# A change to a kernel

A Trainium2 kernel in Tile. Each change is traced through the code before it is run; then its result is given, and at the end why.

## The inputs

From the reference program:

~~~python
D_MODEL = 1024
BATCH = 1
SEQ = 256
DEPTH = 2
GRID_W = 64
CTX_LEN = 256
N_MIXERS = 4
Q_BLOCK = 128
ROPE_BASE = 10000.0
EPS = 1e-6
ADA_CHUNKS = 6
RET_HEADS = 4
RET_DK = D_MODEL // RET_HEADS
RET_DV = 2 * RET_DK
RET_CHUNK = 128
DIFF_HEADS = 8
DIFF_DH = D_MODEL // (2 * DIFF_HEADS)
DIFF_DV = 2 * DIFF_DH
NA_HEADS = 16
NA_DH = D_MODEL // NA_HEADS
NA_WIN_H = 8
NA_WIN_W = 16
MLA_HEADS = 16
MLA_Q_RANK = 256
MLA_KV_RANK = 128
MLA_NOPE = 64
MLA_ROPE = 32
MLA_V = 64
MLA_QK = MLA_NOPE + MLA_ROPE
FFN_HIDDEN = -(-8 * D_MODEL // (3 * 256)) * 256
HEAD_DIM = 64
ROT_DIM = HEAD_DIM // 4
ROPE_THETA = 500000.0
A_Q_HEADS = 8
A_KV_HEADS = 2
A_WINDOW = 128
B_GROUPS = ((128, 1), (512, 4), (2048, 16))
N_B_GROUPS = 3
B_HEADS_PER_GROUP = 4
D_FF = 4 * D_MODEL
PLE_DIM = 256
N_BRANCHES = 2
LN_EPS = 1e-5
DEEPNORM_ALPHA = (2 * DEPTH) ** 0.25
DEEPNORM_BETA = (8 * DEPTH) ** -0.25
A_Q_W = A_Q_HEADS * HEAD_DIM
A_KV_W = A_KV_HEADS * HEAD_DIM
B_W = B_HEADS * HEAD_DIM
def setup_inputs(seed=0):
    out = dict(first_inputs(seed))
    for name, value in second_inputs(seed + 1).items():
        if name != "x":
            out[name + "_2"] = value
    return out
def setup_inputs(seed=0):
    import zlib
    import numpy as np
    out = dict(_drawn_inputs(seed))
    spreads = {}
    factors = {'ret_norm_g': 8.0,
     'diff_q_norm_g': 8.0,
     'diff_k_norm_g': 8.0,
     'diff_lambda': 8.0,
     'diff_subln_g': 28.014,
     'b_gate_2': 8.0,
     'a_sink_2': 59.026,
     'w_branch_a_2': 3.319,
     'w_branch_b_2': 4.367,
     'b_ple_gate_2': 5.841}
    for name, (base, spread) in spreads.items():
        noise = np.random.default_rng([zlib.crc32(name.encode()), seed]).standard_normal(out[name].shape)
        drawn = base * np.exp(spread * noise) if base else spread * noise
        out[name] = __import__('jax').numpy.asarray(drawn.astype(out[name].dtype))
    for name, factor in factors.items():
        out[name] = (out[name] * factor).astype(out[name].dtype)
    return out
~~~

## The kernel

This version passes the check below. Parts that the changes do not touch are left out, as marked.

~~~python
import math
from contextlib import ExitStack
import concourse.bass as bass
import concourse.tile as tile
from concourse import bass_isa, mybir
from concourse._compat import with_exitstack
F32 = mybir.dt.float32
F32R = mybir.dt.float32r
BF16 = mybir.dt.bfloat16
AF = mybir.ActivationFunctionType
OP = mybir.AluOpType
AX = mybir.AxisListType
PSUM = bass.MemoryType.PSUM
D = 1024
RMS_EPS = 1e-6
LN_EPS = 1e-5
ALPHA = 4.0 ** 0.25
FFN = 2816
DFF = 4096
LAMBDA_INIT = 0.8 - 0.6 * math.exp(-0.3)
class Act:
    def __init__(self, hi, lo):
        self.hi, self.lo = hi, lo
@with_exitstack
def tile_blocks(ctx: ExitStack, tc: tile.TileContext, a, out, stop=None):
    nc = tc.nc
    pe, act, dve, pool = nc.tensor, nc.scalar, nc.vector, nc.gpsimd
    wp = ctx.enter_context(tc.tile_pool(name="weights", bufs=1))
    st = ctx.enter_context(tc.tile_pool(name="state", bufs=1))
    tp = ctx.enter_context(tc.tile_pool(name="temps", bufs=1))
    dr = ctx.enter_context(tc.tile_pool(name="dram", bufs=1, space=bass.MemoryType.DRAM))
    pp = ctx.enter_context(tc.tile_pool(name="psum", bufs=4, space=PSUM))
    SIZES = {"C0": 1024, "C1": 512, "P8": 2048, "P4": 1024, "D4": 1024, "G0": 1024, "G1": 1024}
# ... lines 34 to 37 left out
    def slot(tag, dt=F32R):
        return st.tile([128, SIZES[tag]], dt, tag=tag, name=tag)
    def t2(dt=F32):
        return tp.tile([128, 512], dt, tag="t2", name="t2", bufs=4)
    def tiny(n):
        if n > 8:
            return tp.tile([128, 16], F32, tag="tw", name="tw", bufs=2)[:, 0:n]
        return tp.tile([128, 8], F32, tag="ti", name="ti", bufs=20)[:, 0:n]
    def acc(rows=128, cols=512):
        return pp.tile([128, 512], F32, tag="acc", name="acc")[:rows, :cols]
    def sc(rows=128, cols=512):
        return pp.tile([128, 512], F32, tag="sc", name="sc", bufs=2)[:rows, :cols]
    def tr(cols=512):
        return pp.tile([128, 512], F32, tag="tr", name="tr", bufs=2)[:, :cols]
    def ta():
        return tp.tile([128, 512], F32, tag="ta", name="ta", bufs=4)
    def f(ap):
        return ap.bitcast(F32)
    def mm3(ps, lh, ll, rh, rl, start, stop):
        pe.matmul(ps, lh, rl, start=start, stop=False)
        pe.matmul(ps, lh, rh, start=False, stop=False)
        pe.matmul(ps, ll, rh, start=False, stop=stop)
    mhalf = st.tile([128, 8], F32, name="mhalf")
    pool.memset(mhalf, -0.5)
    act.activation(tiny(8), mhalf, AF.Tanh)
    cst = st.tile([128, 192], F32, name="cst")
    act.dma_start(cst, a["cst"])
    vec = st.tile([128, 224], F32, name="vec")
    nc.sync.dma_start(vec, a["vec"])
    row = st.tile([128, 280], F32, name="row")
    ident = cst[:, 0:128]
# ... lines 69 to 71 left out
    adab = vec[:, 16:112].rearrange("p (l c k) -> p l c k", l=2, c=6)
# ... lines 73 to 75 left out
    decay, qg, kg = row[:, 0:8], row[:, 8:72], row[:, 72:136]
    subg, sink = row[:, 136:264], row[:, 264:280]
# ... lines 78 to 85 left out
    def warm(n):
        z = slot("P4", F32)
        dve.memset(z[:, 0:512], 0.0)
        p = pp.tile([128, 512], F32, tag="acc", name="acc")
        for i in range(n):
            pe.matmul(p, z[:, 0:128], z[:, 0:512], start=True, stop=True)
    warm(5)
    def rsqrt(src, n, scale, eps):
        v = tiny(8)[:, :n]
        dve.tensor_scalar(v, src, scale, eps, op0=OP.mult, op1=OP.add)
        r = tiny(8)[:, :n]
        pool.tensor_tensor(r, v, mhalf[:, :n], op=OP.pow)
        return r
    def split(src, hi, lo):
        act.activation(hi, src, AF.Copy)
        dve.tensor_sub(lo, src, f(hi))
    def raw_units(src, kc, n):
        step = 1024 // n
        for k0 in range(0, kc, step):
            kk = min(step, kc - k0)
            r = wp.tile([128, 1024], F32, tag="raw", name="raw", bufs=3)[:, :kk * n]
            piece = src[:, k0:k0 + kk]
            if len(piece.shape) == 4:
                rv = r.rearrange("p (k s n) -> p k s n", k=kk, s=piece.shape[2])
                for i in range(piece.shape[2]):
                    nc.sync.dma_start(rv[:, :, i], piece[:, :, i])
            else:
                nc.sync.dma_start(r.rearrange("p (k n) -> p k n", n=n), piece)
            yield k0, kk, r
    bg, pace = [], [0.0, 120]
    def background(name, rate, jobs):
        bg.extend((name, rate, j) for j in jobs)
    def step():
        while bg:
            try:
                with tc.high_priority(offset=-pace[1]):
                    next(bg[0][2])
                return
            except StopIteration:
                bg.pop(0)
    def require(name):
        while any(b[0] == name for b in bg):
            step()
    def split_unit(r, n):
        h = wp.tile([128, 1024], F32R, tag="wh", name="wh", bufs=4)[:, :n]
        l = wp.tile([128, 1024], F32R, tag="wl", name="wl", bufs=4)[:, :n]
        split(r, h, l)
        return h, l
    def units(src, kc, n):
        for k0, kk, r in raw_units(src, kc, n):
            pace[0] = pace[0] + bg[0][1] if bg else 0.0
            while pace[0] >= 1:
                pace[0] -= 1
                step()
            h, l = split_unit(r, kk * n)
            hv, lv = h.rearrange("p (k n) -> p k n", n=n), l.rearrange("p (k n) -> p k n", n=n)
            yield k0, kk, hv, lv
    def rows_view(w):
        return w.rearrange("(k p) n -> p k n", p=128)
    def proj_tok(src, kc, tiles, n=512, t_outer=0):
        ps = [acc(cols=n) for _ in tiles]
        held = []
        for k0, kk, h, l in units(src, kc, n):
# ... lines 149 to 160 left out
    def run(g):
        r = None
        for r in g:
            pass
        return r
    def proj_feat(src, kc, n, x, t0, t1):
        ps = [acc(cols=t1 - t0) for _ in range(n // 128)]
        for k0, kk, h, l in units(src, kc, n):
            for i, p in enumerate(ps):
                for k in range(kk):
                    kg_ = k0 + k
                    w = slice(i * 128, (i + 1) * 128)
                    xh, xl = x.hi(kg_, t0, t1), x.lo(kg_, t0, t1)
                    mm3(p, h[:, k, w], l[:, k, w], xh, xl, kg_ == 0, kg_ == kc - 1)
        return ps
# ... lines 176 to 189 left out
    def ln_stats(xt):
        bs = tiny(12).rearrange("p (a b) -> p a b", a=2)
        for hf in range(2):
            dve.bn_stats(bs[:, hf], xt[:, hf * 512:(hf + 1) * 512])
        mv = tiny(2)
        dve.bn_aggr(mv, bs)
        return mv[:, 0:1], rsqrt(mv[:, 1:2], 1, 1.0, LN_EPS)
    def ln_rows(xt):
        mean, r = ln_stats(xt)
        nb = tiny(1)
        dve.scalar_tensor_tensor(nb, mean, -1.0, r, op0=OP.mult, op1=OP.mult)
        x0, x1 = xt[:, 0:512], xt[:, 512:1024]
        act.activation(x1, x1, AF.Identity, scale=r, bias=nb)
        dve.tensor_scalar(x0, x0, mean, r, op0=OP.subtract, op1=OP.mult)
        return [x0, x1]
    def turn(xn, c):
        ps = tr()
        for i in range(2):
            for t in range(2):
                o = ((c + i) % 4) * 128
                pe.transpose(ps[:, i * 256 + t * 128:i * 256 + t * 128 + 128], xn[t][(c + i) // 4][:, o:o + 128], ident)
        return ps.rearrange("p (c t) -> p c t", c=2)
    def affine(src, c, hi, lo, sc, sh):
        v = t2().rearrange("p (c t) -> p c t", c=2)
        act.activation(v[:, 0], src[:, 0], AF.Identity, scale=sc(c), bias=sh(c))
        dve.tensor_scalar(v[:, 1], src[:, 1], sc(c + 1), sh(c + 1), op0=OP.mult, op1=OP.add)
        split(v, hi, lo)
# ... lines 217 to 230 left out
    def proj_last(src, kc, tiles, epi, feat):
        ps = [[acc(), acc()] for _ in tiles] if len(tiles) == 2 else None
        assert ps or kc == 4
        def cols(k0, k1, n):
            return units(src[:, k0:k1, n * 512:(n + 1) * 512], k1 - k0, 512)
# ... lines 236 to 241 left out
        held = [list(cols(kc - 4, kc, n)) for n in range(2)]
        for t, (x, t0) in enumerate(tiles):
# ... lines 244 to 251 left out
            epi(t, p)
    def act256(hi, lo):
        hv, lv = hi.rearrange("p (c t) -> p c t", t=256), lo.rearrange("p (c t) -> p c t", t=256)
        x = Act(lambda k, a_, b_: hv[:, k, a_:b_], lambda k, a_, b_: lv[:, k, a_:b_])
        x.hv, x.lv = hv, lv
        x.quad = lambda k, col, hi: (hv if hi else lv)[:, k:k + 4, col:col + 128]
        return x
    def to_feat(s, hi, lo):
        pt = tr()
        for i in range(4):
            pe.transpose(pt[:, i * 128:(i + 1) * 128], s[:, i * 128:(i + 1) * 128], ident)
        split(pt.rearrange("p (c t) -> p c t", c=4), hi, lo)
    mods = [st.tile([128, 6, 8, 2], F32, name=f"mods{l}") for l in range(2)]
    tc_ = tiny(16)
    act.activation(tc_, cT, AF.Tanh, scale=0.5)
    sT = st.tile([128, 16], F32, name="sT")
    dve.scalar_tensor_tensor(sT, tc_, 1.0, cT, op0=OP.add, op1=OP.mult)
    dve.tensor_scalar(sT, sT, 0.5, None, op0=OP.mult)
    sTv = sT.rearrange("p (k s) -> p k s", s=2)
    sTh, sTl = [st.tile([128, 16], F32R, name=n_) for n_ in ("sTh", "sTl")]
    split(sT, sTh, sTl)
    sThv, sTlv = [t.rearrange("p (k s) -> p k s", s=2) for t in (sTh, sTl)]
    def ada_load(q):
        w = []
        for c in range(2):
            t = slot((("A2", "A3"), ("A4", "A5"), ("A6", "P8"), ("A2", "A3"))[q][c], F32).rearrange("p (k n) -> p k n", k=8)
            for k in (0, 4):
                nc.sync.dma_start(t[:, k:k + 4], rows_view(a["ada_w"][0])[:, k:k + 4, c * D + q * 256:c * D + q * 256 + 256])
            w.append(t)
        return w
    def ada_first(q, w):
        for c in range(2):
            ps = sc(rows=2, cols=256)
            for k0 in (0, 4):
                h, l = split_unit(w[c][:, k0:k0 + 4].rearrange("p k n -> p (k n)"), 1024)
                hv, lv = [t.rearrange("p (k n) -> p k n", n=256) for t in (h, l)]
                for k in range(4):
                    mm3(ps, sThv[:, k0 + k], sTlv[:, k0 + k], hv[:, k], lv[:, k], k0 + k == 0, k0 + k == 7)
            s = t2()[0:2, 0:256]
            act.activation(s, ps, AF.Copy)
            pt = tr(cols=4).rearrange("p (k s) -> p k s", s=2)
            for k in range(2):
                pe.transpose(pt[:, k], s[:, k * 128:(k + 1) * 128], ident[0:2, 0:2])
            dve.scalar_tensor_tensor(mods[0][:, c, q * 2:q * 2 + 2], pt, float(c),
                                     adab[:, 0, c, q * 2:q * 2 + 2].unsqueeze(2).to_broadcast([128, 2, 2]),
                                     op0=OP.add, op1=OP.add)
    def ada_cols(l, c, n, streams, gates=None, scratch=None):
        ac = [tp.tile([128, 256], F32, tag="ad", name="ad", bufs=2) for _ in streams]
        lo = c * D + n * 256
        if gates:
            for s in streams:
                nc.sync.dma_start(gates[s][:, n * 256:(n + 1) * 256], a["ada_b"][l, lo:lo + 256].partition_broadcast(128))
        for k0 in range(0, 8, 2):
            r = wp.tile([128, 512], F32, tag="rb", name="rb", bufs=2)
            rv = r.rearrange("p (k n) -> p k n", n=256)
            nc.sync.dma_start(rv, rows_view(a["ada_w"][l])[:, k0:k0 + 2, lo:lo + 256])
            for k in range(2):
                for s in streams:
                    w = sTv[:, k0 + k, s:s + 1]
                    if k0 + k == 0:
                        dve.tensor_scalar(ac[s], rv[:, k], w, None, op0=OP.mult)
                    else:
                        dve.scalar_tensor_tensor(ac[s], rv[:, k], w, ac[s], op0=OP.mult, op1=OP.add)
            yield
        for s in streams:
            rt = tp.tile([128, 256], F32, tag="ar", name="ar", bufs=1)
            pool.partition_all_reduce(rt, ac[s], 128, bass_isa.ReduceOp.add)
            if scratch is not None:
                nc.sync.dma_start(scratch[:, n * 256:(n + 1) * 256], rt[0:1])
                continue
            if gates:
                g = gates[s][:, n * 256:(n + 1) * 256]
                dve.tensor_add(g, g, rt)
                continue
            rv = rt.rearrange("p (k n) -> p k n", n=128)
            dve.tensor_tensor(rv, rv, ident.unsqueeze(1).to_broadcast([128, 2, 128]), op=OP.mult)
            m = tp.tile([128, 2], F32, tag="tb", name="tb", bufs=2)
            dve.tensor_reduce(m, rv, AX.X, OP.add)
            dve.scalar_tensor_tensor(mods[l][:, c, n * 2:n * 2 + 2, s], m, 1.0 if c in (1, 4) else 0.0,
                                     adab[:, l, c, n * 2:n * 2 + 2], op0=OP.add, op1=OP.add)
    def mod_fns(l, c, s):
        return (lambda k: mods[l][:, c + 1, k, s:s + 1]), (lambda k: mods[l][:, c, k, s:s + 1])
    def modulator(l, c, xs, acts):
        norm = {}
        def epi(t):
            norm[t] = rms_rows(xs[t])
        def feat(t):
            x, col, s = acts(t)
            feat_tile(norm[t], col, x, *mod_fns(l, c, s))
        return epi, feat
    def gated(xt, ps, gate, n):
        cs = slice(n * 512, (n + 1) * 512)
        t = t2()
        dve.tensor_tensor(t, ps, gate[:, cs], op=OP.mult)
        dve.tensor_add(xt[:, cs], xt[:, cs], t)
    ropeR_c = cb0[:, 0:512].rearrange("p (t d) -> p t d", t=2)
    ropeR_s = cb0[:, 512:1024].rearrange("p (t d) -> p t d", t=2)
    def act512(hh, hl):
        hv, lv = [[t.rearrange("p (c t) -> p c t", t=512) for t in ts] for ts in (hh, hl)]
        x = Act(lambda k, p, q: hv[k // 4][:, k % 4, p:q], lambda k, p, q: lv[k // 4][:, k % 4, p:q])
        x.pair = lambda k, col, hi: (hv if hi else lv)[k // 4][:, k % 4:k % 4 + 2, col:col + 256]
        x.quad = lambda k, col, hi: (hv if hi else lv)[k // 4][:, 0:4, col:col + 128]
        return x
# ... lines 355 to 384 left out
    log_gamma = st.tile([128, 8], F32, name="log_gamma")
    dve.tensor_scalar(log_gamma, decay, 0.0, None, op0=OP.min)
    dve.scalar_tensor_tensor(log_gamma, lg_p, -2.0, log_gamma, op0=OP.mult, op1=OP.add)
    ret_gh = st.tile([128, 16], F32, name="ret_gh")
    dve.tensor_scalar(ret_gh, ret_g, 0.5, None, op0=OP.mult)
    lg256, lg_neg = [st.tile([128, 8], F32, name=n_) for n_ in ("lg256", "lg_neg")]
    dve.tensor_scalar(lg256, log_gamma, 256.0, None, op0=OP.mult)
    dve.tensor_scalar(lg_neg, log_gamma, -1.0, None, op0=OP.mult)
    def mod_first(q):
        for s in range(2):
            sc, sh = mod_fns(0, 0, s)
            for k in (2 * q,):
                affine(xT[s][:, k:k + 2], k, h0.pair(k, s * 256, True), h0.pair(k, s * 256, False), sc, sh)
# ... lines 398 to 401 left out
    def ret_qk_src(h):
        return wqk[:, :, :, h * 256:(h + 1) * 256]
    def ret_decay(h):
        dt = slot("D4", F32).rearrange("p (j i) -> p j i", j=2)
        lf, lb = log_gamma[:, h:h + 1], log_gamma[:, 4 + h:5 + h]
        v2 = lambda t: t.rearrange("p (j i) -> p j i", j=2)
        u, v = t2(), t2()
        act.activation(u, cb1, AF.Exp, scale=lf, bias=lg256[:, h:h + 1])
        act.activation(v, cb1, AF.Exp, scale=lg_neg[:, 4 + h:5 + h], bias=lg256[:, 4 + h:5 + h])
        dve.tensor_tensor(dt[:, :, 0:256], v2(u), v2(v), op=OP.add)
        u, v = t2(), t2()
        dve.tensor_scalar(u, cb1, 0.0, lf, op0=OP.max, op1=OP.mult)
        dve.tensor_scalar(v, cb1, 0.0, lg_neg[:, 4 + h:5 + h], op0=OP.min, op1=OP.mult)
        dve.tensor_add(u, u, v)
        act.activation(dt[:, :, 256:512], v2(u), AF.Exp)
        for j in range(2):
            dg = dt[:, j, 256 + j * 128:384 + j * 128]
            dve.tensor_add(dg, dg, ident)
        return dt
# ... lines 421 to 439 left out
    def ret_in(h, g=None):
        qk, qkl = slot("A0"), slot("A1")
        qkv, qklv = [t.rearrange("p (c t) -> p c t", t=512) for t in (qk, qkl)]
        ret_qk(g or proj_tok(ret_qk_src(h), 8, tok4), qkv, qklv)
        vh, vl = [slot(t).rearrange("p (t d) -> p t d", t=4) for t in ("A2", "A3")]
        ps = run(proj_tok(wr[:, :, 2048 + h * 512:2560 + h * 512], 8, tok4))
        for t in range(4):
            split(ps[t], vh[:, t], vl[:, t])
        return qkv, qklv, vh, vl
# ... lines 449 to 463 left out
    def ret_gate(h):
        sg = slot("A6", F32).rearrange("p (c t) -> p c t", c=4)
        ps = proj_feat(wr[:, :, 4096 + h * 512:4608 + h * 512], 8, 512, h0, 0, 512)
        for c in range(4):
            th = t2()
            act.activation(th, ps[c], AF.Tanh, scale=0.5)
            dve.scalar_tensor_tensor(th, th, 1.0, ps[c], op0=OP.add, op1=OP.mult)
            act.activation(sg[:, c], th, AF.Copy, scale=ret_gh[:, h * 4 + c:h * 4 + c + 1])
        return sg
    def ret_av(loc, cro, vh, vl, sg, place):
# ... lines 474 to 505 left out
        return Act(lambda k, p, q: zv[:, k, p:q], lambda k, p, q: zlv[:, k, p:q])
    def ret_out(h, z, gates):
        xs = x_lat + x_ctx
        for n in range(2):
            src = wro[:, h * 4:h * 4 + 4, n * 512:(n + 1) * 512]
            ps = run(proj_tok(src, 4, [(z, t * 128) for t in range(4)]))
            for t in range(4):
                gated(xs[t], ps[t], gates[t // 2], n)
    first = proj_tok(ret_qk_src(0), 8, tok4)
    ada_first(0, w_first[0])
    for q in range(4):
# ... lines 517 to 520 left out
        mod_first(q)
        next(first)
        if q == 1:
            nc.sync.dma_start(cb1, a["ret_cst"][:, 0:512])
            nc.sync.dma_start(cb0, a["ret_cst"][:, 512:1536])
    gates = [slot("G0", F32), slot("G1", F32)]
    background("gate", 1, [ada_cols(0, 2, n, (0, 1), gates) for n in range(4)])
    background("ffn", 0.8, [ada_cols(0, c, n, (0, 1)) for c in (3, 4) for n in range(4)])
    pend = None
    for h in range(4):
        dt = ret_decay(h)
        qk, qkl, vh, vl = ret_in(h, first if h == 0 else None)
        loc, cro = ret_scores(qk, qkl, dt)
        if pend:
            require("gate")
        if pend and h < 3:
            ret_out(h - 1, pend, gates)
        sg = ret_gate(h)
        z = ret_av(loc, cro, vh, vl, sg, ("A0", "A1") if h == 3 else ("A4", "A5"))
        if h == 3:
            ret_out(2, pend, gates)
        pend = z
    require("ffn")
    x_all = x_lat + x_ctx
    h1 = act512([slot("H0"), slot("H1")], [slot("H2"), slot("H3")])
    epi, feat = modulator(0, 3, x_all, lambda t: (h1, t, t // 2))
    def gated_all(xs, gates, epi):
        def f_(t, ps):
            for n in range(2):
                gated(xs[t], ps[n], gates[t // 2], n)
            epi(t)
        return f_
    proj_last(wro[:, 12:16], 4, [(pend, t * 128) for t in range(4)], gated_all(x_all, gates, epi), feat)
    feat(3)
    def done(name, xs):
        if stop != name:
            return False
        for t, x in enumerate(xs):
            nc.sync.dma_start(out[t * 128:(t + 1) * 128], x)
        return True
    if done("ret", x_all):
        return
    def swiglu(l, x, ntok, cols, places, xs, gates, first_split, ends):
        w1, w2 = rows_view(a["ffn_w_in"][l]), rows_view(a["ffn_w_out"][l])
        per = 2048 // ntok
        nt = ntok // 128
        for part, (c0, c1) in enumerate(cols):
            hid = [None] * (c1 - c0)
            for c in range(c0, c1, 2):
                spans = [(0, ntok)]
                if first_split and c < 2 * first_split:
                    spans = [(0, ntok // 2), (ntok // 2, ntok)]
                if (c - c0) % per == 0:
                    th, tl = [slot(p).rearrange("p (c t) -> p c t", t=ntok) for p in places[(c - c0) // per]]
                held = [[(k0, kk, h, lo) for k0, kk, h, lo in units(w1[:, :, o + c * 128:o + c * 128 + 256], 8, 256)]
                        for o in (0, FFN)]
                for s in range(2):
                    i = (c - c0) % per + s
                    hid[c - c0 + s] = (th, tl, i)
                for p, q in spans:
                    ps = [[acc(cols=q - p) for _ in range(2)] for _ in range(2)]
                    for g in range(2):
                        for k0, kk, h, lo in held[g]:
                            for s in range(2):
                                w = slice(s * 128, s * 128 + 128)
                                for k in range(kk):
                                    mm3(ps[g][s], h[:, k, w], lo[:, k, w], x.hi(k0 + k, p, q), x.lo(k0 + k, p, q),
                                        k0 + k == 0, k0 + k == 7)
                    for s in range(2):
                        i = (c - c0) % per + s
                        u = t2()[:, 0:q - p]
                        act.activation(u, ps[0][s], AF.Tanh, scale=0.5)
                        dve.scalar_tensor_tensor(u, u, 1.0, ps[0][s], op0=OP.add, op1=OP.mult)
                        dve.scalar_tensor_tensor(u, u, 0.5, ps[1][s], op0=OP.mult, op1=OP.mult)
                        split(u, th[:, i, p:q], tl[:, i, p:q])
            require("gate")
            hx = Act(lambda k, p, q, hid=hid: hid[k][0][:, hid[k][2], p:q], lambda k, p, q, hid=hid: hid[k][1][:, hid[k][2], p:q])
            tiles = [(hx, t * 128) for t in range(nt)]
            last = part == len(cols) - 1
            if not last or nt > 2:
                c1_ = c1 - 4 if last else c1
                for n in range(2):
                    ps = run(proj_tok(w2[:, c0:c1_, n * 512:(n + 1) * 512], c1_ - c0, tiles))
                    for t in range(nt):
                        gated(xs[t], ps[t], gates[t // 2], n)
            if last:
                if nt > 2:
                    k_ = c1 - c0 - 4
                    hx = Act(lambda k, p, q, hx=hx: hx.hi(k + k_, p, q), lambda k, p, q, hx=hx: hx.lo(k + k_, p, q))
                    tiles, c0 = [(hx, t * 128) for t in range(nt)], c1 - 4
                epi, feat = ends()
                proj_last(w2[:, c0:c1], c1 - c0, tiles, gated_all(xs, gates, epi), feat)
                return feat
    gates = [slot("G0", F32), slot("G1", F32)]
    scratch = dr.tile([1, D], F32, name="gate_row")
    background("gate", 1, [ada_cols(0, 5, n, (0, 1), gates) for n in range(4)])
    background("mods", 1.3, [ada_cols(1, c, n, (0, 1)) for c in (0, 1) for n in range(4)])
    background("mods", 1.3, [ada_cols(1, 2, n, (0,), scratch=scratch) for n in range(4)])
    background("mods", 1.3, [ada_cols(1, c, n, (0,)) for c in (3, 4) for n in range(4)])
    hl1, hc1 = [None] * 2
    def l1_in():
        nonlocal hl1, hc1
        require("mods")
        hl1, hc1 = act256(slot("H0"), slot("H1")), act256(slot("H2"), slot("H3"))
        return modulator(1, 0, x_all, lambda t: ((hl1, hc1)[t // 2], t % 2, t // 2))
    feat = swiglu(0, h1, 512, [(0, 12), (12, 22)], [("A0", "A1"), ("A2", "A3"), ("A4", "A5")], x_all, gates, 1, l1_in)
    if done("L0", x_all):
        return
    lamv = tp.tile([128, 256], F32, tag="ad", name="ad", bufs=2)[:, 0:256]
    pool.dma_start(lamv, a["lam"].partition_broadcast(128))
    ropeD = tp.tile([128, 256], F32, tag="ar", name="ar", bufs=1)[:, 0:256]
    pool.dma_start(ropeD, a["diff_cst"])
    ropeD_c, ropeD_s = [ropeD[:, i * 128:(i + 1) * 128].rearrange("p (t d) -> p t d", t=2) for i in range(2)]
    prod = tp.tile([128, 256], F32, tag="ad", name="ad", bufs=2)[:, 0:128].rearrange("p (a d) -> p a d", a=2)
    lv = lamv.rearrange("p (a b d) -> p a b d", a=2, b=2)
    dve.tensor_tensor(prod, lv[:, :, 0], lv[:, :, 1], op=OP.mult)
    lsum = tiny(2)
    dve.tensor_reduce(lsum, prod, AX.X, OP.add)
    lexp = tiny(2)
    act.activation(lexp, lsum, AF.Exp)
    nlam = st.tile([128, 1], F32, name="nlam")
    dve.tensor_sub(nlam, lexp[:, 1:2], lexp[:, 0:1])
    dve.tensor_scalar(nlam, nlam, -LAMBDA_INIT, None, op0=OP.add)
    dve.tensor_scalar(subg, subg, 1.0 - LAMBDA_INIT, None, op0=OP.mult)
    def gain_tables(g, scale, tabs):
        gs = tp.tile([128, 256], F32, tag="ad", name="ad", bufs=2)[:, 0:64]
        dve.tensor_scalar(gs, g, scale, None, op0=OP.mult)
        dve.tensor_tensor(tabs[:, 0], ropeD_c, gs.unsqueeze(1).to_broadcast([128, 2, 64]), op=OP.mult)
        v = tabs[:, 1].rearrange("p t (r q d) -> p t r q d", r=2, q=2)
        c = ropeD_s.rearrange("p t (r q d) -> p t r q d", r=2, q=2)
        g4 = gs.rearrange("p (r q d) -> p r q d", r=2, q=2)
        for t in range(2):
            for q in range(2):
                dve.tensor_tensor(v[:, t, :, q], c[:, t, :, q], g4[:, :, 1 - q], op=OP.mult)
        return tabs
    tabs = slot("C1", F32).rearrange("p (i s t d) -> p i s t d", i=2, s=2, t=2)
    qtab = gain_tables(qg, 0.125, tabs[:, 0])
    ktab = gain_tables(kg, 1.0, tabs[:, 1])
    feat(3)
    wd = rows_view(a["diff_w_in"][0])
    tok2 = [(hl1, 0), (hl1, 128)]
    tokd = tok2 + [(hc1, 0), (hc1, 128)]
    def head_norm(ps, tab, t):
        u, v = t2(), t2()
        g3 = lambda x: x.rearrange("p (h d) -> p h d", h=8)
        act.activation(u, ps, AF.Square)
        ss = tiny(8)
        dve.tensor_reduce(ss, g3(u), AX.X, OP.add)
        r = rsqrt(ss, 8, 1.0 / 64, RMS_EPS)
        dve.tensor_tensor(g3(v), g3(ps), r.unsqueeze(2).to_broadcast([128, 8, 64]), op=OP.mult)
        if t is None:
            dve.tensor_tensor(g3(u), g3(v), kg.unsqueeze(1).to_broadcast([128, 8, 64]), op=OP.mult)
            return u
        w = t2()
        v5, w5 = [x.rearrange("p (h r q d) -> p h r q d", h=8, r=2, q=2) for x in (v, w)]
        s5 = tab[:, 1, t].rearrange("p (r q d) -> p r q d", r=2, q=2)
# ... lines 677 to 683 left out
    gates = [slot("G0", F32)]
# ... lines 685 to 691 left out
    def diff_q(n):
        for ps in proj_tok(wd[:, :, n * 512:(n + 1) * 512], 8, tok2):
            yield
        for t in range(2):
            tk = slice(t * 128, (t + 1) * 128)
            to_feat(head_norm(ps[t], qtab, t), qh[:, n * 4:n * 4 + 4, tk], ql[:, n * 4:n * 4 + 4, tk])
# ... lines 698 to 780 left out
    def weave(main, other, every=1):
        r, i = None, 0
        for r in main:
            i += 1
            if i % every == 0:
                next(other, None)
        return r
    run(diff_q(0))
# ... lines 789 to 792 left out
    kv1 = weave(diff_kv(1, ("A6", "P8"), ("A2", "A3")), att)
    run(att)
    o1 = [slot(t)[:, 0:1024].rearrange("p (h t) -> p h t", h=4) for t in ("H2", "H3")]
    att = diff_attend(1, kv1, *o1)
    od = Act(lambda k, p, q: (o0, o1)[k // 4][0][:, k % 4, p:q], lambda k, p, q: (o0, o1)[k // 4][1][:, k % 4, p:q])
    wdo = rows_view(a["diff_w_out"][0])
    epi, feat = modulator(1, 3, x_lat, lambda t: (h2, t, 0))
    epi = gated_all(x_lat, gates, epi)
    def diff_out():
        ps = [[acc() for _ in range(2)] for _ in range(2)]
        for half in range(2):
            held = []
            for n in range(2):
                for k0, kk, h, l in units(wdo[:, half * 4:half * 4 + 4, n * 512:(n + 1) * 512], 4, 512):
                    yield
                    held.append((n, half * 4 + k0, kk, h, l))
                    if not half:
                        for t in range(2):
                            out_mm(ps, t, held)
                        held = []
            if half:
                for t in range(2):
                    out_mm(ps, t, held)
                    if t:
                        feat(0)
                    epi(t, ps[t])
    def out_mm(ps, t, held):
        tk = (t * 128, t * 128 + 128)
        for n, k0, kk, h, l in held:
            for k in range(kk):
                mm3(ps[t][n], od.hi(k0 + k, *tk), od.lo(k0 + k, *tk), h[:, k], l[:, k], k0 + k == 0, k0 + k == 7)
    h2 = act256(slot("H0"), slot("H1"))
    g = diff_out()
    for i in range(9):
        next(att, None)
        if i % 2 == 0 and i < 8:
            next(g)
    run(att)
    run(g)
    feat(1)
    if done("diff", x_lat):
        return
    gates = [slot("G0", F32)]
    background("gate", 0.5, [ada_cols(1, 5, n, (0,), gates) for n in range(4)])
    hm = None
    def l2_in():
        nonlocal hm
        hm = act256(slot("H2"), slot("H3"))
        return (lambda t: None), (lambda t: feat_tile([x_lat[t][:, 0:512], x_lat[t][:, 512:1024]], t, hm))
    feat = swiglu(1, h2, 256, [(0, 22)], [("A0", "A3"), ("A1", "A4"), ("A2", "A5")], x_lat, gates, 0, l2_in)
    feat(1)
    if done("L1", x_lat):
        return
    m0, m1 = slot("C0", F32), slot("C1", F32)
    pool.dma_start(m0, a["masks"][:, 0:1024])
    pool.dma_start(m1, a["masks"][:, 1024:1536])
    mask_a = m0[:, 0:512].rearrange("p (t k) -> p t k", t=2)
    mask_b = [m0[:, 512:1024].rearrange("p (t k) -> p t k", t=2),
              m1[:, 0:256].unsqueeze(1).to_broadcast([128, 2, 256]),
              m1[:, 256:512].unsqueeze(1).to_broadcast([128, 2, 256])]
    gbh = st.tile([128, 2, 16], F32, name="gbh")
    dve.tensor_scalar(gbh, gate_b, 0.5, None, op0=OP.mult)
    xs = x_lat
    def gain(l, i):
        g, b = slot("X2", F32), slot("X3", F32)
        names = (("ln1_g_2", "ln1_b_2"), ("ln2_g_2", "ln2_b_2"))[i // 2]
        pool.dma_start(g, a[names[0]][l].partition_broadcast(128))
        pool.dma_start(b, a[names[1]][l].partition_broadcast(128))
        return g, b
    def post_norm(l, i, late=-150):
        g, b = gain(l, i)
        with tc.high_priority(offset=late):
            for t in range(2):
                dve.tensor_tensor(xs[t], xs[t], g, op=OP.mult)
                dve.tensor_add(xs[t], xs[t], b)
    for l in range(2):
# ... lines 869 to 875 left out
        for t in va_t + vb_t:
            pool.memset(f(t), 0.0)
        def va(kt, hl, kvh, odd):
            o = hl * 320 + kvh * 128 + (0 if odd else 64)
            return va_t[kt][:, o:o + 128]
        def vb_place(pair, arr):
            if pair < 4:
                return vb_t[pair // 2], arr * 384 + (pair % 2) * 192
            if pair == 4:
                return vb_t[2], arr * 192
            return vb_t[arr // 2], 1536 + (arr % 2) * 192
        def vb(kt, hl, head):
            t, o = vb_place(head // 2, kt * 2 + hl)
            o += (head % 2) * 64
            return t[:, o:o + 128]
        def rope(s, c0, nh, t):
            x = s[:, c0:c0 + nh * 64].rearrange("p (h d) -> p h d", d=64)
            uv = tp.tile([128, 256], F32, tag="ad", name="ad", bufs=2)
            u, v = [uv[:, i * 128:i * 128 + nh * 16].rearrange("p (h d) -> p h d", d=16) for i in range(2)]
            dve.tensor_tensor(u, x[:, :, 0:16], rope2_c[:, t].unsqueeze(1).to_broadcast([128, nh, 16]), op=OP.mult)
            for q in range(2):
                dve.tensor_tensor(v[:, :, q * 8:q * 8 + 8], x[:, :, 8 - q * 8:16 - q * 8],
                                   rope2_s[:, t, q * 8:q * 8 + 8].unsqueeze(1).to_broadcast([128, nh, 8]), op=OP.mult)
            dve.tensor_add(x[:, :, 0:16], u, v)
        def pairs_to_feat(srcs, npairs, dst, p0):
            for p in range(0, npairs, 2):
                m = min(2, npairs - p)
                ps = tr(cols=m * 256)
                for i in range(m):
                    for t in range(2):
                        pe.transpose(ps[:, i * 256 + t * 128:i * 256 + t * 128 + 128],
                                     srcs[t][:, (p + i) * 128:(p + i + 1) * 128], ident)
                split(ps.rearrange("p (c t) -> p c t", c=m), dst[0][:, p0 + p:p0 + p + m], dst[1][:, p0 + p:p0 + p + m])
        def v_split(ps, views):
            for src, hi, lo in views:
                split(src, hi, lo)
        def qkv(nb):
            for ps in proj_tok(wi[:, :, nb * 512:(nb + 1) * 512], 8, tokm):
# ... lines 914 to 965 left out
        def scores(q, k, base, qp, kp, mask, mx):
            s = ta().rearrange("p (t k) -> p t k", t=2)
            pr = slice(base, base + 64)
            for t in range(2):
                ps = sc(cols=256)
                tk = slice(t * 128, t * 128 + 128)
                mm3(ps, q[0][pr, qp, tk], q[1][pr, qp, tk], k[0][pr, kp], k[1][pr, kp], True, True)
                dve.tensor_tensor_reduce(out=s[:, t], in0=ps, in1=mask[:, t], scale=1.0, scalar=-3e38, op0=OP.add,
                                         op1=OP.max, accum_out=mx[:, t:t + 1])
            return s
        def probs_to_feat(s, hi, lo):
            ps = tr()
            for k in range(2):
                for t in range(2):
                    pe.transpose(ps[:, k * 256 + t * 128:k * 256 + t * 128 + 128], s[:, t, k * 128:k * 128 + 128], ident)
            split(ps, hi, lo)
# ... lines 982 to 985 left out
        def place():
            i = probs[0]
            probs[0] += 1
            if i % 2 == 0:
                probs[1] = slot(("H0", "H1")[(i // 2) % 2]).rearrange("p (u l n) -> p u l n", u=2, l=2)
            return probs[1][:, i % 2]
        def weigh(s, r, ps, v, first, last):
            dve.tensor_scalar(s[:, 0], s[:, 0], r[:, 0:1], None, op0=OP.mult)
            act.activation(s[:, 1], s[:, 1], AF.Copy, scale=r[:, 1:2])
            pt = place()
            probs_to_feat(s, pt[:, 0], pt[:, 1])
            for kt in range(2):
                ks = slice(kt * 256, kt * 256 + 256)
                mm3(ps, v(kt, 0), v(kt, 1), pt[:, 0, ks], pt[:, 1, ks], first and kt == 0, last and kt == 1)
        def attend_a():
            out = [None]
            def start(h):
                mx = tiny(2)
                return h, scores(qka, qka, (h % 2) * 64, h // 2, 4 + h // 4, mask_a, mx), mx
# ... lines 1005 to 1031 left out
            def start(n, g, mx):
                head = 4 * g + n
                return scores(qb, kb, (head % 2) * 64, head // 2, head // 2, mask_b[g], mx[:, g])
            def soft(ss, mx):
                nm = tiny(2)
                dve.tensor_reduce(nm, mx.rearrange("p g t -> p t g"), AX.X, OP.max, negate=True)
                sm = tiny(6).rearrange("p (g t) -> p g t", g=3)
                for g in range(3):
                    for t in range(2):
                        act.activation(ss[g][:, t], ss[g][:, t], AF.Exp, bias=nm[:, t:t + 1], accum_out=sm[:, g, t:t + 1])
                sd = tiny(2)
                dve.tensor_reduce(sd, sm.rearrange("p g t -> p t g"), AX.X, OP.add)
                r = tiny(2)
                dve.reciprocal(r, sd)
                return r
# ... lines 1047 to 1106 left out
        def epi(t, ps):
            for n in range(2):
                x = xs[t][:, n * 512:(n + 1) * 512]
                dve.scalar_tensor_tensor(x, x, ALPHA, ps[n], op0=OP.mult, op1=OP.add)
            rows[t] = ln_rows(xs[t])
        def feat(t):
            feat_tile(rows[t], t, hp, lambda c: lnv[:, l, 0, c:c + 1], lambda c: lnv[:, l, 1, c:c + 1])
# ... lines 1114 to 1176 left out
        def feat(t):
            if l == 0:
                feat_tile(rows[t], t, hm, lambda c: lnv[:, 0, 2, c:c + 1], lambda c: lnv[:, 0, 3, c:c + 1])
# ... lines 1180 to 1195 left out
    def feat(v):
        return v.reshape(-1, v.shape[-1] // 128, 128).transpose(2, 0, 1)
# ... lines 1198 to 1205 left out
    def rope2d(d):
        half, qt = d // 2, d // 4
        inv = np.power(f32(10000.0), -np.arange(qt, dtype=f32) / f32(qt)).astype(f32)
        cs, sn = [], []
        for p in (pos // 64, pos % 64):
            ang = (p.astype(f32)[:, None] * inv[None, :]).astype(f32).astype(np.float64)
            cs += [np.cos(ang), np.cos(ang)]
            sn += [-np.sin(ang), np.sin(ang)]
        return [tiles(np.concatenate(v, axis=1).astype(f32)) for v in (cs, sn)]
    def tiles(m):
        return m.reshape(2, 128, -1).transpose(1, 0, 2).reshape(128, -1)
# ... lines 1217 to 1230 left out
_OUTS = [((1, 256, 1024), 'float32')]
def kernel(**inputs):
# ... lines 1233 to 1239 left out
    for name, arr in _layouts(inputs).items():
        arrays[f"in_{name}_dram"] = arr
        aps[name] = nc.dram_tensor(f"in_{name}_dram", arr.shape, _mybir.dt.from_np(arr.dtype), kind="ExternalInput").ap()
    out = nc.dram_tensor("out_0_dram", (256, 1024), _mybir.dt.float32, kind="ExternalOutput").ap()
# ... lines 1244 to 1248 left out
~~~

## The check

Each version is built for the chip and then run in the instruction-level simulator with its race detector on. The run must end, and the outputs must be finite and agree with the reference within bounds. A version can fail by a data race, a semaphore race, a deadlock, NaN or inf, wrong values, a read of memory that it has not written, or a refusal by the build. The simulator fills memory that was never written with NaN and refuses most reads of bytes that still belong to an earlier tile. Tile gives a tile its slot at its first write; tiles of one tag take their slots in the order in which the code first writes them, while other ready work may be reordered; a deadlock over slots is found when the kernel is built.

## Change 1, to the kernel above

~~~diff
--- before.py
+++ after.py
@@ -112,14 +112,13 @@
             else:
                 nc.sync.dma_start(r.rearrange("p (k n) -> p k n", n=n), piece)
             yield k0, kk, r
-    bg, pace = [], [0.0, 120]
+    bg, pace = [], [0.0]
     def background(name, rate, jobs):
         bg.extend((name, rate, j) for j in jobs)
     def step():
         while bg:
             try:
-                with tc.high_priority(offset=-pace[1]):
-                    next(bg[0][2])
+                next(bg[0][2])
                 return
             except StopIteration:
                 bg.pop(0)
@@ -296,39 +295,38 @@
                                      adab[:, 0, c, q * 2:q * 2 + 2].unsqueeze(2).to_broadcast([128, 2, 2]),
                                      op0=OP.add, op1=OP.add)
     def ada_cols(l, c, n, streams, gates=None, scratch=None):
-        ac = [tp.tile([128, 256], F32, tag="ad", name="ad", bufs=2) for _ in streams]
-        lo = c * D + n * 256
+        ac = [tp.tile([128, 512], F32, tag="ad", name="ad", bufs=2) for _ in streams]
+        lo, cs = c * D + n * 512, slice(n * 512, (n + 1) * 512)
         if gates:
             for s in streams:
-                nc.sync.dma_start(gates[s][:, n * 256:(n + 1) * 256], a["ada_b"][l, lo:lo + 256].partition_broadcast(128))
-        for k0 in range(0, 8, 2):
+                nc.sync.dma_start(gates[s][:, cs], a["ada_b"][l, lo:lo + 512].partition_broadcast(128))
+        for k in range(8):
             r = wp.tile([128, 512], F32, tag="rb", name="rb", bufs=2)
-            rv = r.rearrange("p (k n) -> p k n", n=256)
-            nc.sync.dma_start(rv, rows_view(a["ada_w"][l])[:, k0:k0 + 2, lo:lo + 256])
-            for k in range(2):
-                for s in streams:
-                    w = sTv[:, k0 + k, s:s + 1]
-                    if k0 + k == 0:
-                        dve.tensor_scalar(ac[s], rv[:, k], w, None, op0=OP.mult)
-                    else:
-                        dve.scalar_tensor_tensor(ac[s], rv[:, k], w, ac[s], op0=OP.mult, op1=OP.add)
+            nc.sync.dma_start(r, a["ada_w"][l, k * 128:(k + 1) * 128, lo:lo + 512])
+            for s in streams:
+                w = sTv[:, k, s:s + 1]
+                if k == 0:
+                    dve.tensor_scalar(ac[s], r, w, None, op0=OP.mult)
+                else:
+                    dve.scalar_tensor_tensor(ac[s], r, w, ac[s], op0=OP.mult, op1=OP.add)
             yield
         for s in streams:
-            rt = tp.tile([128, 256], F32, tag="ar", name="ar", bufs=1)
-            pool.partition_all_reduce(rt, ac[s], 128, bass_isa.ReduceOp.add)
-            if scratch is not None:
-                nc.sync.dma_start(scratch[:, n * 256:(n + 1) * 256], rt[0:1])
-                continue
-            if gates:
-                g = gates[s][:, n * 256:(n + 1) * 256]
-                dve.tensor_add(g, g, rt)
-                continue
-            rv = rt.rearrange("p (k n) -> p k n", n=128)
-            dve.tensor_tensor(rv, rv, ident.unsqueeze(1).to_broadcast([128, 2, 128]), op=OP.mult)
-            m = tp.tile([128, 2], F32, tag="tb", name="tb", bufs=2)
-            dve.tensor_reduce(m, rv, AX.X, OP.add)
-            dve.scalar_tensor_tensor(mods[l][:, c, n * 2:n * 2 + 2, s], m, 1.0 if c in (1, 4) else 0.0,
-                                     adab[:, l, c, n * 2:n * 2 + 2], op0=OP.add, op1=OP.add)
+            for h in range(2):
+                cs = slice(n * 512 + h * 256, n * 512 + h * 256 + 256)
+                rt = tp.tile([128, 256], F32, tag="ar", name="ar", bufs=1)
+                pool.partition_all_reduce(rt, ac[s][:, h * 256:h * 256 + 256], 128, bass_isa.ReduceOp.add)
+                if scratch is not None:
+                    nc.sync.dma_start(scratch[:, cs], rt[0:1])
+                elif gates:
+                    dve.tensor_add(gates[s][:, cs], gates[s][:, cs], rt)
+                else:
+                    rv = rt.rearrange("p (k n) -> p k n", n=128)
+                    dve.tensor_tensor(rv, rv, ident.unsqueeze(1).to_broadcast([128, 2, 128]), op=OP.mult)
+                    m = tp.tile([128, 2], F32, tag="tb", name="tb", bufs=2)
+                    dve.tensor_reduce(m, rv, AX.X, OP.add)
+                    j = n * 4 + h * 2
+                    dve.scalar_tensor_tensor(mods[l][:, c, j:j + 2, s], m, 1.0 if c in (1, 4) else 0.0,
+                                             adab[:, l, c, j:j + 2], op0=OP.add, op1=OP.add)
     def mod_fns(l, c, s):
         return (lambda k: mods[l][:, c + 1, k, s:s + 1]), (lambda k: mods[l][:, c, k, s:s + 1])
     def modulator(l, c, xs, acts):
@@ -524,8 +522,9 @@
             nc.sync.dma_start(cb1, a["ret_cst"][:, 0:512])
             nc.sync.dma_start(cb0, a["ret_cst"][:, 512:1536])
     gates = [slot("G0", F32), slot("G1", F32)]
-    background("gate", 1, [ada_cols(0, 2, n, (0, 1), gates) for n in range(4)])
-    background("ffn", 0.8, [ada_cols(0, c, n, (0, 1)) for c in (3, 4) for n in range(4)])
+    background("gate", 1, [ada_cols(0, 2, n, (0, 1), gates) for n in range(2)])
+    background("ffn", 1, [ada_cols(0, c, n, (0, 1)) for c in (3, 4) for n in range(2)])
+    background("mods", 1, [ada_cols(1, 0, n, (0, 1)) for n in range(2)])
     pend = None
     for h in range(4):
         dt = ret_decay(h)
@@ -560,6 +559,36 @@
         return True
     if done("ret", x_all):
         return
+    lamv = t2()[:, 0:256]
+    pool.dma_start(lamv, a["lam"].partition_broadcast(128))
+    ropeD = t2()[:, 0:256]
+    pool.dma_start(ropeD, a["diff_cst"])
+    ropeD_c, ropeD_s = [ropeD[:, i * 128:(i + 1) * 128].rearrange("p (t d) -> p t d", t=2) for i in range(2)]
+    prod = t2()[:, 0:128].rearrange("p (a d) -> p a d", a=2)
+    lv = lamv.rearrange("p (a b d) -> p a b d", a=2, b=2)
+    dve.tensor_tensor(prod, lv[:, :, 0], lv[:, :, 1], op=OP.mult)
+    lsum = tiny(2)
+    dve.tensor_reduce(lsum, prod, AX.X, OP.add)
+    lexp = tiny(2)
+    act.activation(lexp, lsum, AF.Exp)
+    nlam = st.tile([128, 1], F32, name="nlam")
+    dve.tensor_sub(nlam, lexp[:, 1:2], lexp[:, 0:1])
+    dve.tensor_scalar(nlam, nlam, -LAMBDA_INIT, None, op0=OP.add)
+    dve.tensor_scalar(subg, subg, 1.0 - LAMBDA_INIT, None, op0=OP.mult)
+    def gain_tables(g, scale, tabs):
+        gs = t2()[:, 0:64]
+        dve.tensor_scalar(gs, g, scale, None, op0=OP.mult)
+        dve.tensor_tensor(tabs[:, 0], ropeD_c, gs.unsqueeze(1).to_broadcast([128, 2, 64]), op=OP.mult)
+        v = tabs[:, 1].rearrange("p t (r q d) -> p t r q d", r=2, q=2)
+        c = ropeD_s.rearrange("p t (r q d) -> p t r q d", r=2, q=2)
+        g4 = gs.rearrange("p (r q d) -> p r q d", r=2, q=2)
+        for t in range(2):
+            for q in range(2):
+                dve.tensor_tensor(v[:, t, :, q], c[:, t, :, q], g4[:, :, 1 - q], op=OP.mult)
+        return tabs
+    tabs = slot("C1", F32).rearrange("p (i s t d) -> p i s t d", i=2, s=2, t=2)
+    qtab = gain_tables(qg, 0.125, tabs[:, 0])
+    ktab = gain_tables(kg, 1.0, tabs[:, 1])
     def swiglu(l, x, ntok, cols, places, xs, gates, first_split, ends):
         w1, w2 = rows_view(a["ffn_w_in"][l]), rows_view(a["ffn_w_out"][l])
         per = 2048 // ntok
@@ -613,10 +642,10 @@
                 return feat
     gates = [slot("G0", F32), slot("G1", F32)]
     scratch = dr.tile([1, D], F32, name="gate_row")
-    background("gate", 1, [ada_cols(0, 5, n, (0, 1), gates) for n in range(4)])
-    background("mods", 1.3, [ada_cols(1, c, n, (0, 1)) for c in (0, 1) for n in range(4)])
-    background("mods", 1.3, [ada_cols(1, 2, n, (0,), scratch=scratch) for n in range(4)])
-    background("mods", 1.3, [ada_cols(1, c, n, (0,)) for c in (3, 4) for n in range(4)])
+    background("gate", 1, [ada_cols(0, 5, n, (0, 1), gates) for n in range(2)])
+    background("mods", 1, [ada_cols(1, 1, n, (0, 1)) for n in range(2)])
+    background("mods", 1, [ada_cols(1, 2, n, (0,), scratch=scratch) for n in range(2)])
+    background("mods2", 1, [ada_cols(1, c, n, (0,)) for c in (3, 4) for n in range(2)])
     hl1, hc1 = [None] * 2
     def l1_in():
         nonlocal hl1, hc1
@@ -626,36 +655,6 @@
     feat = swiglu(0, h1, 512, [(0, 12), (12, 22)], [("A0", "A1"), ("A2", "A3"), ("A4", "A5")], x_all, gates, 1, l1_in)
     if done("L0", x_all):
         return
-    lamv = tp.tile([128, 256], F32, tag="ad", name="ad", bufs=2)[:, 0:256]
-    pool.dma_start(lamv, a["lam"].partition_broadcast(128))
-    ropeD = tp.tile([128, 256], F32, tag="ar", name="ar", bufs=1)[:, 0:256]
-    pool.dma_start(ropeD, a["diff_cst"])
-    ropeD_c, ropeD_s = [ropeD[:, i * 128:(i + 1) * 128].rearrange("p (t d) -> p t d", t=2) for i in range(2)]
-    prod = tp.tile([128, 256], F32, tag="ad", name="ad", bufs=2)[:, 0:128].rearrange("p (a d) -> p a d", a=2)
-    lv = lamv.rearrange("p (a b d) -> p a b d", a=2, b=2)
-    dve.tensor_tensor(prod, lv[:, :, 0], lv[:, :, 1], op=OP.mult)
-    lsum = tiny(2)
-    dve.tensor_reduce(lsum, prod, AX.X, OP.add)
-    lexp = tiny(2)
-    act.activation(lexp, lsum, AF.Exp)
-    nlam = st.tile([128, 1], F32, name="nlam")
-    dve.tensor_sub(nlam, lexp[:, 1:2], lexp[:, 0:1])
-    dve.tensor_scalar(nlam, nlam, -LAMBDA_INIT, None, op0=OP.add)
-    dve.tensor_scalar(subg, subg, 1.0 - LAMBDA_INIT, None, op0=OP.mult)
-    def gain_tables(g, scale, tabs):
-        gs = tp.tile([128, 256], F32, tag="ad", name="ad", bufs=2)[:, 0:64]
-        dve.tensor_scalar(gs, g, scale, None, op0=OP.mult)
-        dve.tensor_tensor(tabs[:, 0], ropeD_c, gs.unsqueeze(1).to_broadcast([128, 2, 64]), op=OP.mult)
-        v = tabs[:, 1].rearrange("p t (r q d) -> p t r q d", r=2, q=2)
-        c = ropeD_s.rearrange("p t (r q d) -> p t r q d", r=2, q=2)
-        g4 = gs.rearrange("p (r q d) -> p r q d", r=2, q=2)
-        for t in range(2):
-            for q in range(2):
-                dve.tensor_tensor(v[:, t, :, q], c[:, t, :, q], g4[:, :, 1 - q], op=OP.mult)
-        return tabs
-    tabs = slot("C1", F32).rearrange("p (i s t d) -> p i s t d", i=2, s=2, t=2)
-    qtab = gain_tables(qg, 0.125, tabs[:, 0])
-    ktab = gain_tables(kg, 1.0, tabs[:, 1])
     feat(3)
     wd = rows_view(a["diff_w_in"][0])
     tok2 = [(hl1, 0), (hl1, 128)]
@@ -796,6 +795,7 @@
     att = diff_attend(1, kv1, *o1)
     od = Act(lambda k, p, q: (o0, o1)[k // 4][0][:, k % 4, p:q], lambda k, p, q: (o0, o1)[k // 4][1][:, k % 4, p:q])
     wdo = rows_view(a["diff_w_out"][0])
+    require("mods2")
     epi, feat = modulator(1, 3, x_lat, lambda t: (h2, t, 0))
     epi = gated_all(x_lat, gates, epi)
     def diff_out():
@@ -833,7 +833,7 @@
     if done("diff", x_lat):
         return
     gates = [slot("G0", F32)]
-    background("gate", 0.5, [ada_cols(1, 5, n, (0,), gates) for n in range(4)])
+    background("gate", 0.5, [ada_cols(1, 5, n, (0,), gates) for n in range(2)])
     hm = None
     def l2_in():
         nonlocal hm
@@ -890,7 +890,7 @@
             return t[:, o:o + 128]
         def rope(s, c0, nh, t):
             x = s[:, c0:c0 + nh * 64].rearrange("p (h d) -> p h d", d=64)
-            uv = tp.tile([128, 256], F32, tag="ad", name="ad", bufs=2)
+            uv = tp.tile([128, 512], F32, tag="ad", name="ad", bufs=2)[:, 0:256]
             u, v = [uv[:, i * 128:i * 128 + nh * 16].rearrange("p (h d) -> p h d", d=16) for i in range(2)]
             dve.tensor_tensor(u, x[:, :, 0:16], rope2_c[:, t].unsqueeze(1).to_broadcast([128, nh, 16]), op=OP.mult)
             for q in range(2):
~~~

### Trace

**Step 1. The diff, hunk by hunk.**
- `pace` becomes `[0.0]`; `step()` drops `tc.high_priority(offset=-pace[1])`.
- `ada_cols`: tag `ad` goes from 256 to 512 columns, `rb` holds one k block of 512 columns, and each reduction runs in two 256-column halves through `ar` and `tb`.
- First background lists: `range(2)`; layer 1 chunk 0 joins as "mods".
- The `lamv`/`ropeD`/`nlam`/`tabs` block moves ahead of `swiglu`, from tags `ad` and `ar` to `t2`; tag `C1` is written earlier.
- Second lists: `range(2)`, chunk 0 gone, chunks 3 and 4 renamed "mods2".
- `require("mods2")` is added before `modulator(1, 3, ...)`.
- The layer 1 gate list uses `range(2)`.
- `rope` takes a 512-column `ad` tile and slices 256.

**Step 2. `pace` and priority.** The printed readers are `pace[0] = pace[0] + bg[0][1] if bg else 0.0` and the `while` loop. The only printed `pace[1]` was in `step()`, and it is removed. Left-out lines cannot be judged. The priority block created no data edge; Tile still derives edges from each tile's accesses. Background work now has ordinary priority at its place in the code.

**Step 3. Do the columns of `ada_cols` line up?**
- n=0: `lo` = c·1024, columns 0..511. n=1: `lo` = c·1024+512, columns 512..1023. Two jobs cover 1024.
- k=0 reads rows 0..127, k=4 rows 512..639, k=7 rows 896..1023. `rows_view` maps row k·128+p to (p, k), so `sTv[:, k, s:s + 1]` still pairs with the same rows.
- `r` is [128, 512], `ac[s]` is [128, 512], `w` is [128, 1]. k=0 overwrites all of `ac[s]` before any accumulation, so no unwritten byte enters.
- Eight trips times two jobs is 16 steps, equal to four trips times four jobs.

**Step 4. The halves.** For n=0, h=0, `cs` is 0..255 and `j`=0; for n=0, h=1, 256..511 and `j`=2; for n=1, h=0, 512..767 and `j`=4; for n=1, h=1, 768..1023 and `j`=6. Each half is two 128-column blocks, so `j:j + 2` is the right pair in `mods` and `adab`. The identity product and X reduction take element p from block k, as intended. The pool operand is SBUF, [128, 256] in and out, the same size as `rt`. The two vector inputs start at partition 0, so the two-quadrant hazard in the Trainium skill's VectorE page does not arise.

**Step 5. Can `ar` with one slot or `ad` with two block?** Half 1's `rt` waits for half 0's DMA to `scratch`, the gate add, or the diagonal product and reduce. All stand earlier and need no later `rt`. Only `bg[0]` is advanced, so the next job starts after `StopIteration`. Its `ac` tiles wait at most for earlier jobs' reductions, already traced. With two streams both `ad` slots are in use, but no third is requested within the job.

**Step 6. `rb` and the synchronous queue.** k=2 reuses k=0's slot after the multiplies of k=0, for both streams. Those depend on `sT` and `ac`, not on a later load. The sync queue gets no wait on a later instruction from this.

**Step 7. Who writes the gates first?** The bias DMA fills `gates[s][:, cs]` for 512 columns; each half then adds its 256 in place. `require("gate")` precedes `ret_out(h - 1, ...)`. For layer 0 chunk 5, the head may still be "mods" for layer 1 chunk 0. `require("gate")` repeatedly calls `step()` on the head, passes through that job and finishes both gate jobs. The old `G0`/`G1` readers, `proj_last(wro...)`, are traced before the new jobs start.

**Step 8. Is every modulation chunk ready?** Layer 0 chunks 3 and 4 are "ffn", closed by `require("ffn")`. Layer 1 chunk 0 and chunk 1 are both "mods" with streams (0, 1), and `l1_in` calls `require("mods")`. Chunk 2 fills `scratch` under the same name. Is chunk 3 or 4 read early now that `l1_in` skips "mods2"? `modulator(1, 0, ...)` reads chunks 0 and 1 only. `modulator(1, 3, x_lat, ...)` reads 3 and 4 for s=0, and `require("mods2")` stands on the line before it. `scratch`'s reader is left out, but its full writer set finishes at the old boundary.

**Step 9. "mods2" during the differential attention.** It uses `ad`, `rb`, `ar`, `tb` and `mods[1]`. `ropeD` and `lamv` formerly lived in `ar` and `ad`; they now live in `t2` and have ended. Left-out parts of `diff_kv` and `diff_attend` cannot be checked for those tags. Printed `rope` comes after `require("mods2")` and the last gate requirement, so it holds its `ad` tile beside no open job.

**Step 10. `t2` rotation in the moved block.** First writes are `lamv` slot 1, `ropeD` 2, `prod` 3, first `gs` 4. The second `gs` takes slot 1 after the `prod` product read `lamv`. `ropeD` survives to `ktab`. No fifth live tile exists, and subsequent `t2` users wait for earlier reads only.

**Step 11. Moved reads.** `subg`, `qg` and `kg` are views of `row`, which retention has already used through `decay`. No printed `swiglu` line reads `subg` before its scaling. `tabs` uses 2·2·2·64 = 512 columns, exactly `C1`. If `cb1` is its former occupant, its last printed reads are in `ret_decay(3)`, earlier. `swiglu` allocates no `C1`. `nlam` keeps its own state tile.

**Step 12. Space.** `ad` grows by 2·1024 = 2048 bytes per partition. The Trainium skill's SBUF page leaves about 208 KiB. Known parts: weights 12288+16384+16384+4096 = 49152; temps 8192+128+640+8192+4096+1024+64 = 22336; printed `SIZES` 30720; printed small state tiles about 4096. The tags A0..A6, H0..H3, X0..X3 have left-out sizes. With the sizes their uses suggest (8192, 8192 and 4096 bytes) they add 106496, making 212800. That just fits, but it is an estimate; a further hidden state tile could exceed it. No printed line shows overflow.

**Step 13. Weighing.** The arithmetic, names, rotation and order close. The riskiest new access is the `mods[1]` chunk 3 and 4 read after being split into "mods2", closed by `require("mods2")`. The remaining doubt is the narrow space margin, which would end in a build refusal. The forecast is a pass.

Verdict before the run: it passes the check (chance of passing: 77 in 100).

### Result

The version passed the check.

## Why change 1 passed

A near version deadlocked:

~~~text
DeadlockException: Deadlock detected!
Tile ad_7233 (needed by I-7234, InstTensorTensor from kernel.py::635) is waiting for a slot of tag 'ad' (without tag= or offset=, a tile's tag is its name) of pool 'temps' (bufs=2); all of that tag's slots are held by ad_6964, ad_7229.
Tile ar_7500 (needed by I-7501, InstPartitionAllReduce from kernel.py::317) is waiting for a slot of tag 'ar' (without tag= or offset=, a tile's tag is its name) of pool 'temps' (bufs=1); all of that tag's slots are held by ar_7231.
[cut]
~~~

From that version to this one (the hunks that bear on the fault; one other is left out):

~~~diff
--- before.py
+++ after.py
@@ -560,4 +560,34 @@
     if done("ret", x_all):
         return
+    lamv = t2()[:, 0:256]
+    pool.dma_start(lamv, a["lam"].partition_broadcast(128))
+    ropeD = t2()[:, 0:256]
+    pool.dma_start(ropeD, a["diff_cst"])
+    ropeD_c, ropeD_s = [ropeD[:, i * 128:(i + 1) * 128].rearrange("p (t d) -> p t d", t=2) for i in range(2)]
+    prod = t2()[:, 0:128].rearrange("p (a d) -> p a d", a=2)
+    lv = lamv.rearrange("p (a b d) -> p a b d", a=2, b=2)
+    dve.tensor_tensor(prod, lv[:, :, 0], lv[:, :, 1], op=OP.mult)
+    lsum = tiny(2)
+    dve.tensor_reduce(lsum, prod, AX.X, OP.add)
+    lexp = tiny(2)
+    act.activation(lexp, lsum, AF.Exp)
+    nlam = st.tile([128, 1], F32, name="nlam")
+    dve.tensor_sub(nlam, lexp[:, 1:2], lexp[:, 0:1])
+    dve.tensor_scalar(nlam, nlam, -LAMBDA_INIT, None, op0=OP.add)
+    dve.tensor_scalar(subg, subg, 1.0 - LAMBDA_INIT, None, op0=OP.mult)
+    def gain_tables(g, scale, tabs):
+        gs = t2()[:, 0:64]
+        dve.tensor_scalar(gs, g, scale, None, op0=OP.mult)
+        dve.tensor_tensor(tabs[:, 0], ropeD_c, gs.unsqueeze(1).to_broadcast([128, 2, 64]), op=OP.mult)
+        v = tabs[:, 1].rearrange("p t (r q d) -> p t r q d", r=2, q=2)
+        c = ropeD_s.rearrange("p t (r q d) -> p t r q d", r=2, q=2)
+        g4 = gs.rearrange("p (r q d) -> p r q d", r=2, q=2)
+        for t in range(2):
+            for q in range(2):
+                dve.tensor_tensor(v[:, t, :, q], c[:, t, :, q], g4[:, :, 1 - q], op=OP.mult)
+        return tabs
+    tabs = slot("C1", F32).rearrange("p (i s t d) -> p i s t d", i=2, s=2, t=2)
+    qtab = gain_tables(qg, 0.125, tabs[:, 0])
+    ktab = gain_tables(kg, 1.0, tabs[:, 1])
     def swiglu(l, x, ntok, cols, places, xs, gates, first_split, ends):
         w1, w2 = rows_view(a["ffn_w_in"][l]), rows_view(a["ffn_w_out"][l])
@@ -626,34 +656,4 @@
     if done("L0", x_all):
         return
-    lamv = tp.tile([128, 512], F32, tag="ad", name="ad", bufs=2)[:, 0:256]
-    pool.dma_start(lamv, a["lam"].partition_broadcast(128))
-    ropeD = tp.tile([128, 256], F32, tag="ar", name="ar", bufs=1)[:, 0:256]
-    pool.dma_start(ropeD, a["diff_cst"])
-    ropeD_c, ropeD_s = [ropeD[:, i * 128:(i + 1) * 128].rearrange("p (t d) -> p t d", t=2) for i in range(2)]
-    prod = tp.tile([128, 512], F32, tag="ad", name="ad", bufs=2)[:, 0:128].rearrange("p (a d) -> p a d", a=2)
-    lv = lamv.rearrange("p (a b d) -> p a b d", a=2, b=2)
-    dve.tensor_tensor(prod, lv[:, :, 0], lv[:, :, 1], op=OP.mult)
-    lsum = tiny(2)
-    dve.tensor_reduce(lsum, prod, AX.X, OP.add)
-    lexp = tiny(2)
-    act.activation(lexp, lsum, AF.Exp)
-    nlam = st.tile([128, 1], F32, name="nlam")
-    dve.tensor_sub(nlam, lexp[:, 1:2], lexp[:, 0:1])
-    dve.tensor_scalar(nlam, nlam, -LAMBDA_INIT, None, op0=OP.add)
-    dve.tensor_scalar(subg, subg, 1.0 - LAMBDA_INIT, None, op0=OP.mult)
-    def gain_tables(g, scale, tabs):
-        gs = tp.tile([128, 512], F32, tag="ad", name="ad", bufs=2)[:, 0:64]
-        dve.tensor_scalar(gs, g, scale, None, op0=OP.mult)
-        dve.tensor_tensor(tabs[:, 0], ropeD_c, gs.unsqueeze(1).to_broadcast([128, 2, 64]), op=OP.mult)
-        v = tabs[:, 1].rearrange("p t (r q d) -> p t r q d", r=2, q=2)
-        c = ropeD_s.rearrange("p t (r q d) -> p t r q d", r=2, q=2)
-        g4 = gs.rearrange("p (r q d) -> p r q d", r=2, q=2)
-        for t in range(2):
-            for q in range(2):
-                dve.tensor_tensor(v[:, t, :, q], c[:, t, :, q], g4[:, :, 1 - q], op=OP.mult)
-        return tabs
-    tabs = slot("C1", F32).rearrange("p (i s t d) -> p i s t d", i=2, s=2, t=2)
-    qtab = gain_tables(qg, 0.125, tabs[:, 0])
-    ktab = gain_tables(kg, 1.0, tabs[:, 1])
     feat(3)
     wd = rows_view(a["diff_w_in"][0])
~~~

The easiest place to break was the `lamv`/`ropeD`/`prod` block, because this change splits off "mods2" and `l1_in` calls only `require("mods")`. A "mods2" job may thus be suspended when `swiglu` returns, holding an `ad` tile that only its later reduction releases.

In the near version the block stood there on the jobs' tags. By the diff's line numbers, line 635 of that version is the product that writes `prod`, so `ad_7233` is `prod`. By tag and number `ad_7229` is `lamv`, `ar_7231` is `ropeD`, and `ad_6964` is the open job's accumulator. `prod` lacks an `ad` slot. `lamv` is released by the product that writes `prod`. The accumulator is released by `partition_all_reduce`, whose `ar_7500` waits for `ropeD`. `ropeD` is released only by `gain_tables`, whose `gs` also queues on `ad` behind `prod`. The cycle closes.

The passing version allocates `lamv = t2()[:, 0:256]`, `ropeD`, `prod` and `gs` from `t2`, which `ada_cols` never uses. That is what cuts the cycle: at the new, earlier place a two-stream "mods" job may be open too, so moving the block alone is no general protection.

In the original kernel the block used `ad` and `ar` safely, because every job queued by then was named "gate", "ffn" or "mods" and drained before it. The slot rule comes from the check's description and the message; the holders from the code. No run of the move alone or of the change of tags alone is shown.

On a chip. No chip run of this version is shown, and a pass in the simulator leaves that open.

The trace in hindsight. The forecast was right. Steps 9 and 10 carry it: step 9 notes that "mods2" uses `ad` and `ar` while `lamv` and `ropeD` "now live in `t2`", and step 10 shows four `t2` slots suffice. Neither states that the old tags would have closed a cycle through a suspended job, so the main risk was closed almost by accident; step 13 ranked the `mods[1]` read instead.

Step 12's sum of 212800 bytes recounts correctly, but its 106496 bytes for A, H and X tags are a guess; the pass settles only that the kernel fits, not the margin. Step 11 on `cb1` in `C1`, step 8 on the reader of `scratch` and step 9 on the attention rested on left-out lines; the result shows no fault there in the simulator.

To carry over. When a change lets a suspended generator job cross a point where all jobs used to be drained, check whether code there takes tiles of that job's tags before the job's own release is traced, and follow each held slot to its releasing instruction.
